# A change to a kernel

A Trainium2 kernel in raw Bass. Each change is traced through the code before it is run; then its result is given, and at the end why.

## The inputs

From the reference program:

~~~python
D_MODEL = 1024
BATCH = 1
SEQ = 1024
DEPTH = 1
CHUNK = 64
D_MIX = D_MODEL
D_CONV = D_MIX // 2
CONV_GROUPS = 8
CONV_WIDTH = 31
HEAD_DIM = 64
N_HEADS = (D_MIX - D_CONV) // HEAD_DIM
N_KV = 2
GROUP = N_HEADS // N_KV
WINDOW = 128
WINDOW_CHUNKS = WINDOW // CHUNK
IN_COLS = 2 * D_CONV + N_HEADS * HEAD_DIM + 2 * N_KV * HEAD_DIM
N_EXPERTS = 32
TOP_K = 4
D_FF = D_MODEL
SWIGLU_LIMIT = 7.0
SWIGLU_ALPHA = 1.702
EXPERT_BLOCK = 128
EPS = 1e-5
kernel_name = "hybrid_conformer_swa_sink_moe_block"
_drawn_inputs = setup_inputs
def setup_inputs(seed: int = 0) -> dict:
    key = jax.random.key(seed)
    ks = jax.random.split(key, 20)
    f32 = jnp.float32
    nrm = lambda k, shape, s: jax.random.normal(k, shape, f32) * s
    return {
        "x": nrm(ks[0], (BATCH, SEQ, D_MODEL), 1.0),
        "norm1_g": 1.0 + nrm(ks[1], (D_MODEL,), 0.02),
        "w_in": nrm(ks[2], (D_MODEL, IN_COLS), D_MODEL ** -0.5),
        "conv_w": nrm(ks[3], (CONV_WIDTH, D_CONV), CONV_WIDTH ** -0.5),
        "conv_b": nrm(ks[4], (D_CONV,), 0.02),
        "conv_ln_g": 1.0 + nrm(ks[5], (D_CONV,), 0.02),
        "conv_ln_b": nrm(ks[6], (D_CONV,), 0.02),
        "q_norm_g": 1.0 + nrm(ks[7], (HEAD_DIM,), 0.02),
        "k_norm_g": 1.0 + nrm(ks[8], (HEAD_DIM,), 0.02),
        "sinks": nrm(ks[9], (N_HEADS,), 1.0),
        "w_out": nrm(ks[10], (D_MIX, D_MODEL), D_MIX ** -0.5),
        "norm2_g": 1.0 + nrm(ks[11], (D_MODEL,), 0.02),
        "router_w": nrm(ks[12], (D_MODEL, N_EXPERTS), D_MODEL ** -0.5),
        "router_b": nrm(ks[13], (N_EXPERTS,), 0.01),
        "w1": nrm(ks[14], (N_EXPERTS, D_MODEL, 2 * D_FF), D_MODEL ** -0.5),
        "b1": nrm(ks[15], (N_EXPERTS, 2 * D_FF), 0.02),
        "w2": nrm(ks[16], (N_EXPERTS, D_FF, D_MODEL), D_FF ** -0.5),
        "b2": nrm(ks[17], (N_EXPERTS, D_MODEL), 0.02),
    }
def setup_inputs(seed=0):
    import zlib
    import numpy as np
    out = dict(_drawn_inputs(seed))
    spreads = {}
    factors = {'q_norm_g': 6.055, 'k_norm_g': 3.577, 'sinks': 4.121, 'b1': 5.498, 'b2': 6.289}
    for name, (base, spread) in spreads.items():
        noise = np.random.default_rng([zlib.crc32(name.encode()), seed]).standard_normal(out[name].shape)
        drawn = base * np.exp(spread * noise) if base else spread * noise
        out[name] = __import__('jax').numpy.asarray(drawn.astype(out[name].dtype))
    for name, factor in factors.items():
        out[name] = (out[name] * factor).astype(out[name].dtype)
    return out
~~~

## The kernel

This version passes the check below. Parts that the changes do not touch are left out, as marked.

~~~python
from contextlib import ExitStack
import numpy as np
import concourse.bass as bass
from concourse import mybir
P = 128
SEQ, D = 1024, 1024
NT = SEQ // P
KD = D // P
D_CONV, WIDTH = 512, 31
CT = D_CONV // P
PAD = WIDTH - 1
HD, NH, NKV = 64, 8, 2
GROUP = NH // NKV
QKV = NH * HD + 2 * NKV * HD
CHUNK = 64
WIN = 3 * CHUNK
# ... lines 17 to 23 stand in the diff
NEG = -1.0e30
HALF = 512
def hybrid_block(nc, x, norm1_g, w_in, conv_w, conv_b, conv_ln_g, conv_ln_b, q_norm_g, k_norm_g, sinks,
                 w_out, norm2_g, router_w, router_b, w1, b1, w2, b2, out):
    f32, bf16, i32, u32 = mybir.dt.float32, mybir.dt.bfloat16, mybir.dt.int32, mybir.dt.uint32
    ALU, ACT, AX = mybir.AluOpType, mybir.ActivationFunctionType, mybir.AxisListType
    ds = bass.ds
    x2 = x.rearrange("b s d -> (b s) d")
    out2 = out.rearrange("b s d -> (b s) d")
    rows_d = nc.dram_tensor("token_rows", [SEQ, ROW], f32, kind="Internal").ap()
    with ExitStack() as ctx:
        ctx.enter_context(nc.allow_non_contiguous_dma(reason="small constants"))
        def sb(name, shape, dt=f32):
            return ctx.enter_context(nc.sbuf_tensor(name, shape, dt))
        def sem(name):
            return ctx.enter_context(nc.semaphore(name))
        KW = 256
        arena = sb("arena", [P, 184 * KW + 192])
        def part(kib, *shape):
            at = int(kib * KW)
            n = int(np.prod(shape))
            flat = arena[:, at:at + n]
            if len(shape) == 1:
                return flat
            if len(shape) == 2:
                return flat.rearrange("p (a b) -> p a b", a=shape[0])
            return flat.rearrange("p (a b c) -> p a b c", a=shape[0], b=shape[1])
# ... lines 51 to 61 left out
        zeros = part(140, D)[0:2, :]
        onehot = part(152.5, 1024).bitcast(bf16).rearrange("p (t s) -> p t s", t=NT)
        qs = part(0, QKV - NKV * HD)
        sq = part(2.5, QKV - NKV * HD)
        qn = part(5, GROUP + 1, NKV, HD)
        qT = part(7.5, GROUP, P)
        S = part(9.5, NH, WIN)
        prob = part(15.5, NH, SLOTS)
        PTc = part(23.5, NH, P)
        PTp = part(27.5, NH, CHUNK)
        mask_first = part(29.5, WIN)
        mask_rest = part(30.25, WIN)
# ... lines 74 to 79 stand in the diff
        hb = part(96, 4, D)
        vrow = part(112, 2, ROW)
        zT = part(128, CT, PAD + SEQ)
        sqT = part(128, CT, SEQ)
        xh = part(128, 2, D)
        vT = part(136, KD, P)
        sqx = part(24, D)
        sigl = part(121, 2, HALF)
        hsq = part(121, D)
        cT = part(144.5, CT, SEQ)
        aT = part(160.5, CT, SEQ)
        xin = part(144.5, NT, D)
        kT = part(176.5, CHUNK + SEQ)
# ... lines 93 to 99 stand in the diff
        ones_f = sb("ones_f", [P, P])
        ones_ln = sb("ones_ln", [P, P])
        ones_b = sb("ones_b", [P, P], bf16)
# ... lines 103 to 108 left out
        cols = sb("cols", [P, 32 + CT * WIDTH])
        b1T = sb("b1T", [P, NE * 2 * MT])
        rw = sb("rw", [P, KD, NE])
# ... lines 112 to 134 left out
        nE = sb("nE", [P, NE])
        rka = sb("rka", [P, NT, NE])
        rkd = sb("rkd", [P, NT, NE])
# ... lines 138 to 150 stand in the diff
        G1, G2, CB, LG, LB, QG, KG, CW = 0, 8, 16, 20, 24, 28, 29, 32
        def col(c):
# ... lines 153 to 162 stand in the diff
        q_mm, kv_mm, q_ev, kv_ev = sem("q_mm"), sem("kv_mm"), sem("q_ev"), sem("kv_ev")
        hss, hrs, qn_ready = sem("hss"), sem("hrs"), sem("qn_ready")
        qt_mm, qt_ev, s_mm, s_ev = sem("qt_mm"), sem("qt_ev"), sem("s_mm"), sem("s_ev")
        m_ready, e_ready, p_ready = sem("m_ready"), sem("e_ready"), sem("p_ready")
        pt_mm, pt_ev, o_mm, o_ev = sem("pt_mm"), sem("pt_ev"), sem("o_mm"), sem("o_ev")
        conv_done, mean_mm, cen_done, csq_done, var_mm = (sem(n) for n in (
            "conv_done", "mean_mm", "cen_done", "csq_done", "var_mm"))
        lvar, lrs, cn_done, sil_act, mix_ready = (sem(n) for n in (
            "lvar", "lrs", "cn_done", "sil_act", "mix_ready"))
        wo_mm, h_ready, h_sq, h_rs, v_ready = (sem(n) for n in ("wo_mm", "h_ready", "h_sq", "h_rs", "v_ready"))
        vt_mm, vt_ev, lg_mm, lg_neg, eg_ready, gate_ready, mask_ready = (sem(n) for n in (
            "vt_mm", "vt_ev", "lg_mm", "lg_neg", "eg_ready", "gate_ready", "mask_ready"))
        gt_mm, gt_ev, b2_mm, h2_ready = sem("gt_mm"), sem("gt_ev"), sem("b2_mm"), sem("h2_ready")
        row_out = [sem(f"row_out{i}") for i in range(2)]
        h_out = [sem(f"h_out{i}") for i in range(4)]
        rank_mm, diag_ready, tab_mm, tab_ready = (sem(n) for n in ("rank_mm", "diag_ready", "tab_mm", "tab_ready"))
        w1_in = [sem(f"w1_in{c}") for c in range(4)]
        w2_in = [sem(f"w2_in{c}") for c in range(2)]
        oh_ready, idx_mm, idx_ready, gath_in = sem("oh_ready"), sem("idx_mm"), sem("idx_ready"), sem("gath_in")
        xt_mm, xt_ev, cur_ready = sem("xt_mm"), sem("xt_ev"), sem("cur_ready")
        hid_mm, hid_free, g1_ready, sg_ready, sg_free, act_ready = (sem(n) for n in (
            "hid_mm", "hid_free", "g1_ready", "sg_ready", "sg_free", "act_ready"))
        y_mm, yT_ev, yt_mm, yt_ev = sem("y_mm"), sem("yT_ev"), sem("yt_mm"), sem("yt_ev")
# ... lines 186 to 192 stand in the diff
            sp.wait_ge(gate_ready, t + 1)
            sp.dma_start(rows_d[t * P:(t + 1) * P, :], vrow[:, t % 2, :]).then_inc(row_out[t % 2], 16)
            sp.wait_ge(h2_ready, t + 1)
            sp.dma_start(out2[t * P:(t + 1) * P, :], hb[:, t % 4, :]).then_inc(h_out[t % 4], 16)
        def expert(w, e):
            return w[e] if isinstance(e, int) else w[ds(e, 1), :, :].rearrange("e a b -> (e a) b")
        def load_w1(sp, c, e):
            src = expert(w1, e)
            for side in range(2):
                lo = side * FF + c * 256
                sp.dma_start(w1_sb[:, :, lo:lo + 256],
                             src[:, lo:lo + 256].rearrange("(k p) n -> p k n", p=P)).then_inc(w1_in[c], 16)
        def load_w2(sp, c, e):
            src = expert(w2, e)
            sp.dma_start(w2_sb[:, :, c * HALF:(c + 1) * HALF],
                         src[:, c * HALF:(c + 1) * HALF].rearrange("(k p) n -> p k n", p=P)).then_inc(w2_in[c], 16)
        @block.sync
# ... lines 210 to 215 stand in the diff
                             ).then_inc(wcv_in, 16)
            sp.dma_start(w_qkv, w_in[:, 2 * D_CONV:].rearrange("(k p) n -> p k n", p=P)).then_inc(wqkv_in, 16)
            sp.wait_ge(glu_mm, 2 * CT)
            sp.dma_start(w_o[:, 0:CT, :], w_out[0:D_CONV, :].rearrange("(k p) n -> p k n", p=P)).then_inc(wo_in, 16)
            for g in range(NKV):
                lo = D_CONV + g * GROUP * HD
                sp.dma_start(w_o[g * HD:(g + 1) * HD, CT:KD, :],
                             w_out[lo:lo + GROUP * HD, :].rearrange("(j p) n -> p j n", p=HD)).then_inc(wo_in, 16)
            sp.wait_ge(pt_ev, 3 * NT)
            sp.wait_ge(o_mm, NT)
            sp.wait_ge(z_ready, 2 * CT)
            for c in range(4):
                load_w1(sp, c, 0)
            sp.wait_ge(var_mm, 2)
            sp.dma_start(b2_sb, b2).then_inc(b2_in, 16)
            for t in range(NT):
                if t >= 2:
                    sp.wait_ge(h_ready, t - 1)
                sp.dma_start(xh[:, t % 2, :], x2[t * P:(t + 1) * P, :]).then_inc(xh_in[t % 2], 16)
# ... lines 235 to 238 left out
            sp.wait_ge(wo_mm, 2 * NT)
            for c in range(2):
                load_w2(sp, c, 0)
            sp.wait_ge(tab_ready, 1)
            n_pass = sp.value_load(tabI[0:1, 128:129], min_val=NE, max_val=QMAX)
            with sp.Fori(1, n_pass) as q:
                e = sp.value_load(tabI[0:1, ds(q, 1)], min_val=0, max_val=NE - 1)
                for c in range(4):
                    sp.wait_ge(hid_mm, q * MT + (2 * c + 2 - MT))
                    load_w1(sp, c, e)
# ... lines 249 to 254 stand in the diff
            for h in range(2):
                pool.indirect_dma_start(out=gath[:, h, :], out_offset=None, in_=rows_d,
                                        in_offset=bass.IndirectOffsetOnAxis(ap=idx_next[:, h:h + 1], axis=0)
                                        ).then_inc(gath_in, 16)
# ... lines 259 to 264 stand in the diff
            def link(ins):
                own[0] += 1
                ins.then_inc(pool_own, 1)
                pool.wait_ge(pool_own, own[0])
            def rsqrt_mean(dst, src, n, done):
                w = src.shape[-1]
                link(pool.tensor_scalar(src, src, 1.0 / n, EPS, ALU.mult, ALU.add))
                pool.tensor_tensor(dst, src, mhalf[:, 0:w], ALU.pow).then_inc(done, 1)
            link(pool.memset(ident[:], 0.0))
            link(pool.affine_select(out=ident[:], in_=ident[:], compare_op=ALU.not_equal, fill=1.0, base=0,
                                    pattern=[[-1, P]], channel_multiplier=1))
            pool.sem_inc(ident_ready, 1)
# ... lines 277 to 284 left out
            link(pool.affine_select(out=tri_b[:], in_=ones_b[:], compare_op=ALU.is_gt, fill=0.0, base=0,
                                    pattern=[[1, P]], channel_multiplier=-1))
# ... lines 287 to 289 left out
            for lo, base, step in ((0, 2 * CHUNK - 1, -1), (CHUNK, -CHUNK, 1)):
                link(pool.affine_select(out=mask_rest[lo:lo + CHUNK, :], in_=mask_rest[lo:lo + CHUNK, :],
                                        compare_op=ALU.is_ge, fill=NEG, base=base, pattern=[[step, WIN]],
                                        channel_multiplier=0))
            link(pool.affine_select(out=mask_first, in_=mask_rest, compare_op=ALU.is_ge, fill=NEG, base=-CHUNK,
                                    pattern=[[1, WIN]], channel_multiplier=0))
            for dst, pattern, cm in ((iota_s[:], [[1, SLOTS]], 0), (iota_e[:], [[1, NE]], 0),
                                     (tokcode[:, :, 0], [[1, NT]], 0), (tokcode[:, :, 1], [[0, NT]], 1),
# ... lines 298 to 303 stand in the diff
                c, h = divmod(i, 2)
                pool.tensor_tensor(zT[:, c, PAD + h * HALF:PAD + (h + 1) * HALF], sigb[:, i % 2, :],
# ... lines 306 to 311 stand in the diff
                    pool.wait_ge(qn_ready, s)
                rsqrt_mean(rs[:, 1, 0:10], ss[:, 1, 0:10], HD, hrs)
# ... lines 314 to 318 left out
            gather(pool, 1)
            for i in range(4):
# ... lines 321 to 326 stand in the diff
                tier = pool.value_load(tabI[0:1, ds(q + 64, 1)])
                pool.wait_ge(cur_ready, q + 1)
                pool.wait_ge(xt_mm, q * 4 + 4)
# ... lines 330 to 346 stand in the diff
            for m in range(MT):
                a.wait_ge(g1_ready, q8 + m + 1)
                a.wait_ge(sg_free, q8 + m + 1)
                a.activation(sg[:, m % 2, 0:n], g1[:, m % 2, 0:n], ACT.Sigmoid, scale=ALPHA).then_inc(sg_ready, 1)
            def take_yT(d):
                a.wait_ge(y_mm, q8 + d + 1)
                a.activation(yT[:, d, 0:n], bank[2 + d % 2][:, 0:n], ACT.Copy).then_inc(yT_ev, 1)
            def take_y(b):
                a.wait_ge(yt_mm, q2 + b + 1)
# ... lines 356 to 362 stand in the diff
                                    scale=gate_cur[0:w, 0:1])
                if n > P:
                    last = a.activation(ytok[0:n - P, 1, lo:lo + HALF], bank[7][0:n - P, :], ACT.Copy,
                                        scale=gate_cur[0:n - P, 1:2])
                last.then_inc(yt_ev, 1)
            for d in range(6):
                take_yT(d)
            take_y(0)
            take_yT(6)
            take_yT(7)
            take_y(1)
        @block.scalar
        def _(a):
            own = [0]
            def link(ins):
                own[0] += 1
                ins.then_inc(act_own, 1)
# ... lines 380 to 403 stand in the diff
                a.wait_ge(ut_mm, g + 1)
                a.activation(uT[:, k, h * HALF:(h + 1) * HALF], bank[6][:], ACT.Copy, scale=col(G1 + k)
                             ).then_inc(ut_act, 1)
            for i in range(2 * CT):
                a.wait_ge(glu_mm, i + 1)
                if i >= 2:
# ... lines 410 to 415 stand in the diff
                a.activation(sq[:, 0:HALF], bank[4][:], ACT.Square).then_inc(q_ev, 1)
            def take_kv(s):
# ... lines 418 to 420 left out
                a.activation(qs[:, HALF:HALF + P], bank[5][:, 0:P], ACT.Copy)
                a.activation(sq[:, HALF:HALF + P], bank[5][:, 0:P], ACT.Square)
                a.activation(vv[:, s, :], bank[5][:, P:2 * P], ACT.Copy).then_inc(kv_ev, 1)
            def take_qT(s):
                a.wait_ge(qt_mm, s + 1)
                a.activation(qT, bank[6][:].rearrange("p (j q) -> p j q", j=GROUP), ACT.Copy, scale=col(QG))
                a.activation(kT[:, CHUNK + s * P:CHUNK + (s + 1) * P], bank[7][:, 0:P], ACT.Copy, scale=col(KG)
                             ).then_inc(qt_ev, 1)
# ... lines 429 to 433 left out
            def take_PT(s):
                for g in range(NKV):
                    a.wait_ge(pt_mm, 3 * s + g + 1)
                    a.activation(PTc[:, g * GROUP:(g + 1) * GROUP, :],
                                 bank[g][:].rearrange("p (j q) -> p j q", j=GROUP), ACT.Copy).then_inc(pt_ev, 1)
                a.wait_ge(pt_mm, 3 * s + 3)
                a.activation(PTp, bank[2][:].rearrange("p (j q) -> p j q", j=NH), ACT.Copy).then_inc(pt_ev, 1)
# ... lines 441 to 467 left out
            for i in range(2 * CT):
# ... lines 469 to 472 left out
                src = cT[:, c, h * HALF:(h + 1) * HALF]
                a.activation(sigl[:, i % 2, :], src, ACT.Sigmoid, bias=col(LB + c), scale=col(LG + c))
                a.activation(src, src, ACT.Identity, bias=col(LB + c), scale=col(LG + c)).then_inc(sil_act, 1)
# ... lines 476 to 481 left out
            def take_vT(t):
                if t >= 1:
                    a.wait_ge(lg_mm, t)
                for b in range(2):
                    a.wait_ge(vt_mm, 2 * t + b + 1)
                    a.activation(vT[:, 4 * b:4 * b + 4, :], bank[4 + b][:].rearrange("p (k q) -> p k q", k=4),
                                 ACT.Copy).then_inc(vt_ev, 1)
            def gate_exp(t):
                a.wait_ge(lg_neg, t + 1)
                a.activation(eg[:], lg[:], ACT.Exp, bias=gs[:, 0:1]).then_inc(eg_ready, 1)
            def take_GT(t):
                a.wait_ge(gt_mm, t + 1)
                a.activation(GT[:], bank[7][0:NE, 0:P], ACT.Copy).then_inc(gt_ev, 1)
# ... lines 495 to 504 left out
            a.sem_inc(yT_ev, 2)
            a.wait_ge(tab_ready, 1)
# ... lines 507 to 515 stand in the diff
            q32 = v.snap(q * OWN)
            own = [0]
            def link(ins):
                own[0] += 1
                ins.then_inc(dve_loop, 1)
                v.wait_ge(dve_loop, q32 + own[0])
            link(v.tensor_copy(b1c[:], b1T[:, ds(e * (2 * MT), 2 * MT)]))
            def hidden_a(m):
# ... lines 524 to 529 left out
                v.tensor_scalar(l1[:, r, 0:n], bank[r][:, SLOTS:SLOTS + n], b1c[:, MT + m:MT + m + 1], LIMIT + 1.0,
                                ALU.add, ALU.min).then_inc(hid_free, 1)
            def hidden_b(m):
# ... lines 533 to 535 left out
                v.tensor_tensor(tt[:, r, 0:n], g1[:, r, 0:n], sg[:, r, 0:n], ALU.mult).then_inc(dve_loop, 1)
                v.wait_ge(dve_loop, q32 + own[0])
                v.sem_inc(sg_free, 1)
                v.scalar_tensor_tensor(act[:, m, 0:n], l1[:, r, 0:n], 1.0 - LIMIT, tt[:, r, 0:n], ALU.max, ALU.mult
                                       ).then_inc(act_ready, 1)
            hidden_a(0)
            for m in range(1, MT):
                hidden_a(m)
                hidden_b(m - 1)
                if m == 1:
                    link(prep(rank[:, :, ds(e_next, 1)].rearrange("p t o -> p (t o)"), baseB[:, ds(q + 1, 1)]))
# ... lines 547 to 553 stand in the diff
                    v.sem_inc(cur_ready, 1)
                if m == 4:
                    v.wait_ge(idx_mm, q + 2)
                    first, second = take_idx()
                    link(first)
                    second().then_inc(idx_ready, 1)
            hidden_b(MT - 1)
# ... lines 561 to 563 left out
            v.sem_inc(dve_loop, OWN - own[0])
        @block.vector
        def _(v):
            own = [0]
            def link(ins):
                own[0] += 1
                ins.then_inc(dve_own, 1)
                v.wait_ge(dve_own, own[0])
            for t in range(NT):
                v.wait_ge(xrs, t + 1)
                v.tensor_scalar(xin[:, t, :], xin[:, t, :], rs[:, 0, t:t + 1], None, ALU.mult).then_inc(u_ready, 1)
# ... lines 575 to 599 stand in the diff
                                         ALU.mult, ALU.add))
                else:
                    link(v.scalar_tensor_tensor(cT[:, c, :], zT[:, c, j:j + SEQ], col(CW + c * WIDTH + j),
                                                cT[:, c, :], ALU.mult, ALU.add))
            def some_taps(n):
                for c, j in taps[:n]:
                    tap(c, j)
                del taps[:n]
            def norm_qk(s):
# ... lines 609 to 619 left out
                v.tensor_tensor(qn[:, GROUP], qs[:, HALF:HALF + P].rearrange("p (g d) -> p g d", g=NKV),
                                r[:, NH:10].unsqueeze(2).to_broadcast([P, NKV, HD]), ALU.mult).then_inc(qn_ready, 1)
            def softmax_a(s):
# ... lines 623 to 625 left out
                for b in range(4):
                    v.wait_ge(s_mm, 4 * s + b + 1)
                    ins = v.scalar_tensor_tensor(S[:, 2 * b:2 * b + 2, :],
                                                 bank[b][:, 0:2 * WIN].rearrange("p (h w) -> p h w", h=2),
                                                 HD ** -0.5, m, ALU.mult, ALU.add)
                    ins.then_inc(s_ev, 1)
                v.wait_ge(s_ev, 4 * s + 4)
                link(v.tensor_reduce(mx[:], S, AX.X, ALU.max))
# ... lines 634 to 636 left out
            def softmax_b(s):
                v.wait_ge(e_ready, s + 1)
                link(v.tensor_tensor(den[:], den[:], es[:], ALU.add))
                link(v.reciprocal(rden[:], den[:]))
                if s >= 1:
# ... lines 642 to 660 stand in the diff
                t_ = cT[:, c, h * HALF:(h + 1) * HALF]
                v.tensor_tensor(t_, t_, bank[6 + h][:], ALU.subtract).then_inc(cen_done, 1)
            for h in range(2):
                v.wait_ge(var_mm, h + 1)
                v.tensor_scalar_add(rln[:, h, :], bank[6 + h][:], EPS).then_inc(lvar, 1)
            for i in range(2 * CT):
                h, c = divmod(i, CT)
# ... lines 668 to 671 left out
                v.tensor_tensor(t_, t_, rln[:, h, :], ALU.mult).then_inc(cn_done, 1)
            for i in range(2 * CT):
# ... lines 674 to 676 left out
                v.tensor_tensor(t_, t_, sigl[:, i % 2, :], ALU.mult).then_inc(mix_ready, 1)
# ... lines 678 to 692 left out
            def route(t):
# ... lines 694 to 700 left out
                for k in range(1, TOPK):
                    dst = Mf[:, t, :] if k == TOPK - 1 else mk[:, k % 2, :]
# ... lines 703 to 709 left out
                v.tensor_scalar(vrow[:, t % 2, D:ROW], gg[:], gs[:, 2:3], None, ALU.mult).then_inc(gate_ready, 1)
# ... lines 711 to 732 left out
            def prep(ranks, base):
                return v.tensor_scalar(r8[:], ranks, base, None, ALU.subtract)
            def one_hots():
# ... lines 736 to 741 left out
            def take_idx():
# ... lines 743 to 753 left out
            for i in range(5):
                k = 1 << i
                link(v.tensor_tensor(cum[:, (i + 1) % 2, 16:], cum[:, i % 2, 16:], cum[:, i % 2, 16 - k:16 + NE - k],
                                     ALU.add))
            last_pass = cum[:, 1, 16:]
            link(v.tensor_scalar(tb[:, 0, :], last_pass, qcol[:], None, ALU.is_le))
            link(v.tensor_tensor(tb[:, 1, :], tb[:, 0, :], last_pass, ALU.mult))
            v.tensor_reduce(tc[:, 0:1], tb[:, 0, :], AX.X, ALU.add)
            link(v.tensor_reduce(tc[:, 1:2], tb[:, 1, :], AX.X, ALU.max))
            link(v.tensor_scalar(tb[:, 0, :], iota_e[:], tc[:, 0:1], None, ALU.is_equal))
            link(v.tensor_tensor(tb[:, 1, :], tb[:, 0, :], nE[:], ALU.mult))
            v.tensor_reduce(tc[:, 2:3], tb[:, 1, :], AX.X, ALU.add)
# ... lines 766 to 778 stand in the diff
            v.tensor_copy(tabI[:, 0:128], bank[1][:, 0:128])
            v.tensor_copy(baseB[:], bank[1][:, 128:192])
            v.tensor_copy(tabI[:, 128:129], last_pass[:, NE - 1:NE]).then_inc(tab_ready, 1)
            def take_xT(before, i):
                v.wait_ge(xt_mm, before + i + 1)
                for k in (2 * i, 2 * i + 1):
                    last = v.tensor_scalar(xT[:, k, :], bank[6][:, (k % 2) * SLOTS:(k % 2 + 1) * SLOTS],
                                           col(G2 + k), None, ALU.mult)
                last.then_inc(xt_ev, 1)
            for i in range(4):
                take_xT(0, i)
            v.sem_inc(hid_free, 2)
            v.sem_inc(sg_free, 2)
# ... lines 792 to 794 left out
            n_pass = v.value_load(tabI[0:1, 128:129], min_val=NE, max_val=QMAX)
            with v.Fori(0, n_pass) as q:
# ... lines 797 to 805 stand in the diff
            q16, q32 = pe.snap(q * 16 + 16), pe.snap(q * 32 + 32)
            pe.wait_ge(xt_ev, q4)
            for m in range(MT):
# ... lines 809 to 811 left out
                for side in range(2):
                    lo = side * FF + m * P
# ... lines 814 to 861 left out
            down(6, range(MT))
            trans_y(4)
            trans_x(q4, 3)
            down(7, range(MT))
            trans_y(5)
            trans_y(6)
            trans_y(7)
        @block.tensor
# ... lines 870 to 882 stand in the diff
                if k == 0:
                    pe.wait_ge(u_ready, 4 * (h + 1))
                if g >= 2:
                    pe.wait_ge(ut_act if g % 2 == 0 else ut_dve, g // 2)
                for t in range(4):
                    last = pe.transpose(bank[6 + g % 2][:, t * P:(t + 1) * P], xin[:, 4 * h + t, k * P:(k + 1) * P],
                                        ident[:])
                last.then_inc(ut_mm, 1)
            pe.wait_ge(wcv_in, 32)
            for i in range(2 * CT):
                c, h = divmod(i, 2)
                if i < 2:
                    pe.wait_ge(ut_act, KD // 2 * (h + 1))
                    pe.wait_ge(ut_dve, KD // 2 * (h + 1))
                if i >= 2:
                    pe.wait_ge(glu_ev, 2 * (i - 1))
                for side in range(2):
                    for k in range(KD):
                        lo = side * D_CONV + c * P
# ... lines 902 to 907 stand in the diff
                    pe.wait_ge(cols_done, 1)
                else:
                    pe.wait_ge(q_ev, s)
                for k in ks:
                    last = mm(bank[4][:], uT[:, k, s * P:(s + 1) * P], w_qkv[:, k, 0:HALF], start=k == 0,
                              stop=k == KD - 1)
                if KD - 1 in ks:
                    last.then_inc(q_mm, 1)
# ... lines 916 to 922 stand in the diff
                    last = mm(bank[5][:, 0:2 * P], uT[:, k, s * P:(s + 1) * P], w_qkv[:, k, HALF:QKV], start=k == 0,
                              stop=k == KD - 1)
                last.then_inc(kv_mm, 1)
            def trans_q(s):
                pe.wait_ge(qn_ready, s + 1)
                if s >= 1:
                    pe.wait_ge(qt_ev, s)
# ... lines 930 to 932 left out
                pe.transpose(bank[7][:, 0:P], flat[:, GROUP, :], ident[:]).then_inc(qt_mm, 1)
            def scores(s):
                pe.wait_ge(qt_ev, s + 1)
                if s == 0:
                    pe.wait_ge(glu_ev, 4 * CT)
# ... lines 938 to 970 left out
            for s in ATTN:
# ... lines 972 to 974 left out
                if s + 1 < NT:
                    proj_q(s + 1, range(KD - 2))
                if s >= 1:
                    trans_p(s - 1)
                if s + 1 < NT:
                    proj_q(s + 1, [KD - 2, KD - 1])
# ... lines 981 to 986 stand in the diff
                if part_ == 0:
                    if t == 0:
                        pe.wait_ge(wo_in, 48)
# ... lines 990 to 993 left out
                for b in range(2):
                    for i in range(CT):
                        src = (aT if part_ == 0 else cT)[:, i, t * P:(t + 1) * P]
                        k = i + (CT if part_ == 0 else 0)
                        last = mm(bank[2 * (t % 2) + b][:], src, w_o[:, k, b * HALF:(b + 1) * HALF],
# ... lines 999 to 1014 stand in the diff
            def trans_gates(u):
                pe.wait_ge(gate_ready, u + 1)
                pe.wait_ge(lvar, 2)
                pe.transpose(bank[7][0:NE, 0:P], vrow[:, u % 2, D:ROW], ident[:]).then_inc(gt_mm, 1)
# ... lines 1019 to 1028 left out
            for t in range(NT + 1):
# ... lines 1030 to 1047 left out
                if t < NT:
                    if t == 0:
                        pe.wait_ge(mix_ready, CT)
                    if t == NT // 2:
                        pe.wait_ge(mix_ready, 2 * CT)
# ... lines 1053 to 1075 left out
            def slots_to_tokens(n):
# ... lines 1077 to 1082 left out
            def trans_x(before, i):
# ... lines 1084 to 1094 left out
            mm(bank[1][:, 0:192], ones_f[:], diag[:].rearrange("p a b -> p (a b)"), start=True, stop=True
               ).then_inc(tab_mm, 1)
            pe.wait_ge(gath_in, 32)
            for i in range(4):
                trans_x(0, i)
            pe.wait_ge(h2_ready, NT)
            pe.wait_ge(tab_ready, 1)
# ... lines 1102 to 1110 stand in the diff
    import concourse.bacc as bacc
    from concourse.bass_utils import run_bass_kernel_spmd
    nc = bacc.Bacc("TRN2", target_bir_lowering=False, num_devices=1)
# ... lines 1114 to 1122 left out
~~~

## The check

Each version is built for the chip and then run in the instruction-level simulator with its race detector on. The run must end, and the outputs must be finite and agree with the reference within bounds. A version can fail by a data race, a semaphore race, a deadlock, NaN or inf, wrong values, a read of memory that it has not written, or a refusal by the build. The simulator fills memory that was never written with NaN and refuses most reads of bytes that still belong to an earlier tile. The race detector takes semaphore waits and drains, with what follows from them, as order. Queue order serves between TensorE's matmuls and transposes, except in the row-tile case below; on another engine it does not order a compute instruction's write after an earlier compute instruction's read, whatever the distance. It also counts as data races, when nothing orders them, two engines on one PSUM bank and 32-partition quadrant, reads included; two matmuls from different row tiles of one tiling mode into one bank and quadrant; and two Pool instructions in which different Q7 cores both read or both write the same 16 partitions, the cores being counted from each operand's start partition. A wait on an engine's compute instruction covers its earlier compute instructions. Most reads of SBUF or PSUM bytes last written under another tensor's name are refused, padding included.

## Change 1, to the kernel above

~~~diff
--- before.py
+++ after.py
@@ -17,7 +17,7 @@
 NE, TOPK, FF = 32, 4, 1024
 MT = FF // P
 SLOTS = 256
-TIERS = [80, 96, 112, 120, 128, 136, 144, 152, 160, 176, 192, 256]
+TIERS = [96, 104, 112, 120, 128, 136, 144, 152, 160, 168, 176, 192, 216, 256]
 QMAX = NE + SEQ * TOPK // SLOTS
 ROW = D + NE
 LIMIT, ALPHA, EPS = 7.0, 1.702, 1e-5
@@ -74,6 +74,7 @@
         w_qkv = part(32, KD, QKV)
         sigb = part(56, 2, HALF)
         valb = part(60, 2, HALF)
+        tapped = [part(9.5, SEQ), part(23.5, SEQ)]
         w_cv = part(64, KD, 2 * D_CONV)
         w_o = part(64, KD, D)
         uT = part(96, KD, SEQ)
@@ -93,7 +94,7 @@
         vv = part(176.5 + 4.25, NT, P)
         rows30 = part(56, P)
         rows_cw = part(56.5, D_CONV)
-        rows_b1 = part(58.5, 4, P)
+        rows_b1 = part(13.5, 4, P)
         b2_sb = part(140, D)[0:NE, :]
         rln = part(96, 2, HALF)
         ident = sb("ident", [P, P])
@@ -138,13 +139,15 @@
         rank = sb("rank", [P, NT, NE])
         cum = sb("cum", [P, 2, 16 + NE])
         tb = sb("tb", [P, 3, NE])
-        tc = sb("tc", [P, 16])
+        tc = sb("tc", [P, 8])
+        limits = sb("limits", [P, len(TIERS) - 1])
         diag = sb("diag", [P, 3, 64])
         tabI = sb("tabI", [P, 144], i32)
         baseB = sb("baseB", [P, 64])
         r8 = sb("r8", [P, NT])
         idf = sb("idf", [P, 4])
         idx_next = sb("idx_next", [P, 2], i32)
+        first_rows = sb("first_rows", [2, 2], i32)
         idx_cur = sb("idx_cur", [P, 2], i32)
         gate_cur = sb("gate_cur", [P, 2])
         b1c = sb("b1c", [P, 2 * MT])
@@ -153,10 +156,12 @@
             return cols[:, c:c + 1]
         bank = [ctx.enter_context(nc.psum_tensor(f"bank{b}", [P, HALF], f32)) for b in range(8)]
         x_in = [sem(f"x_in{t}") for t in range(NT)]
-        wcv_in, wqkv_in, wo_in, small_in = sem("wcv_in"), sem("wqkv_in"), sem("wo_in"), sem("small_in")
+        wcv_in, wqkv_in, wo_in = sem("wcv_in"), sem("wqkv_in"), sem("wo_in")
+        tap_ready, tap_added = sem("tap_ready"), sem("tap_added")
+        rows_in, small_in = sem("rows_in"), sem("small_in")
         xh_in = [sem(f"xh_in{i}") for i in range(2)]
         b2_in, ident_ready, consts = sem("b2_in"), sem("ident_ready"), sem("consts")
-        cols_mm, cols_done = sem("cols_mm"), sem("cols_done")
+        cols_mm, cols_done, b1_mm, b1_done = sem("cols_mm"), sem("cols_done"), sem("b1_mm"), sem("b1_done")
         xsq, xss, xrs, u_ready = sem("xsq"), sem("xss"), sem("xrs"), sem("u_ready")
         ut_mm, ut_act, ut_dve = sem("ut_mm"), sem("ut_act"), sem("ut_dve")
         glu_mm, glu_ev, z_ready = sem("glu_mm"), sem("glu_ev"), sem("z_ready")
@@ -186,7 +191,9 @@
         added = [sem(f"added{i}") for i in range(2)]
         pool_past = sem("pool_past")
         dve_own, act_own, pool_own, dve_loop = sem("dve_own"), sem("act_own"), sem("pool_own"), sem("dve_loop")
-        N_SMALL = 14
+        FIRST_TAPS = [(1 + 5 * max(i - 2, 0), 1 + 5 * max(i - 1, 0)) for i in range(2 * CT)]
+        assert FIRST_TAPS[-1][1] == WIDTH
+        N_ROWS, N_SMALL = 10, 4
         ATTN = range(NT)
         block = ctx.enter_context(nc.Block())
         def store_rows(sp, t):
@@ -210,6 +217,7 @@
         def _(sp):
             for t in range(NT):
                 sp.dma_start(xin[:, t, :], x2[t * P:(t + 1) * P, :]).then_inc(x_in[t], 16)
+            sp.wait_ge(rows_in, 16 * N_ROWS)
             for h in range(2):
                 sp.dma_start(w_cv[:, 4 * h:4 * h + 4, :],
                              w_in[512 * h:512 * h + 512, 0:2 * D_CONV].rearrange("(k p) n -> p k n", p=P)
@@ -249,6 +257,15 @@
                 for c in range(2):
                     sp.wait_ge(y_mm, q * KD + (4 * c + 4 - KD))
                     load_w2(sp, c, e)
+        def by_tier(eng, tier, body, lo=0, hi=len(TIERS)):
+            if hi - lo == 1:
+                body(TIERS[lo])
+                return
+            mid = (lo + hi) // 2
+            with eng.If(tier < mid):
+                by_tier(eng, tier, body, lo, mid)
+            with eng.Else():
+                by_tier(eng, tier, body, mid, hi)
         def gather(pool, n):
             pool.wait_ge(idx_ready, n)
             pool.sem_inc(pool_past, 1)
@@ -259,6 +276,12 @@
         def add_rows(pool, h, n, rows=None):
             pool.indirect_dma_start(out=out2, out_offset=bass.IndirectOffsetOnAxis(ap=idx_cur[0:n, h:h + 1], axis=0),
                                     in_=ytok[0:n, h, :] if rows is None else rows, in_offset=None, compute_op=ALU.add).then_inc(added[h], 16)
+        def add_pass(pool, n):
+            add_rows(pool, 0, min(n, P))
+            if n > P:
+                add_rows(pool, 1, n - P)
+            else:
+                add_rows(pool, 1, 2, zeros)
         @block.gpsimd
         def _(pool):
             own = [0]
@@ -298,6 +321,9 @@
                                      (tokid[:], [[P, NT]], 1), (qcol[:], [[0, 1]], 1)):
                 link(pool.iota(dst, pattern=pattern, base=0, channel_multiplier=cm,
                                allow_small_or_imprecise_dtypes=True))
+            for i, n in enumerate(TIERS[:-1]):
+                pool.memset(limits[:, i:i + 1], float(n))
+            link(pool.iota(first_rows[:], pattern=[[2, 2]], base=0, channel_multiplier=1))
             pool.sem_inc(consts, 1)
             def glu(i):
                 pool.wait_ge(glu_ev, 2 * (i + 1))
@@ -306,6 +332,11 @@
                                    valb[:, i % 2, :], ALU.mult).then_inc(z_ready, 1)
             for i in range(2 * CT):
                 glu(i)
+                for j in range(*FIRST_TAPS[i]):
+                    pool.wait_ge(tap_ready, j + 1)
+                    if j >= 2:
+                        pool.wait_ge(tap_added, j - 1)
+                    pool.tensor_tensor(cT[:, 0, :], cT[:, 0, :], tapped[j % 2], ALU.add).then_inc(tap_added, 1)
             for s in range(NT):
                 pool.wait_ge(hss, s + 1)
                 if s >= 1:
@@ -321,6 +352,9 @@
                 pool.wait_ge(h_out[i], 16 * (NT // 4))
             pool.wait_ge(b2_mm, NT)
             link(pool.memset(zeros, 0.0))
+            for i in range(2):
+                pool.indirect_dma_start(out=out2, out_offset=bass.IndirectOffsetOnAxis(ap=first_rows[:, i:i + 1], axis=0),
+                                        in_=zeros, in_offset=None, compute_op=ALU.add).then_inc(added[i], 16)
             pool.wait_ge(tab_ready, 1)
             n_pass = pool.value_load(tabI[0:1, 128:129], min_val=NE, max_val=QMAX)
             with pool.Fori(0, n_pass) as q:
@@ -330,17 +364,11 @@
                 gather(pool, q + 2)
                 pool.wait_ge(yt_ev, q * 2 + 2)
                 for i in range(2):
-                    pool.wait_ge(added[i], q * 16)
+                    pool.wait_ge(added[i], q * 16 + 16)
                 pool.sem_inc(pool_past, 1)
-                for i, n in enumerate(TIERS):
-                    with pool.If(tier == i):
-                        add_rows(pool, 0, min(n, P))
-                        if n > P:
-                            add_rows(pool, 1, n - P)
-                        else:
-                            add_rows(pool, 1, 2, zeros)
+                by_tier(pool, tier, lambda n: add_pass(pool, n))
             for i in range(2):
-                pool.wait_ge(added[i], n_pass * 16)
+                pool.wait_ge(added[i], n_pass * 16 + 16)
         def act_pass(a, q, n):
             q8 = a.snap(q * 8)
             q2 = a.snap(q * 2)
@@ -356,7 +384,7 @@
                 if b == 0:
                     a.wait_ge(cur_ready, q + 1)
                     for i in range(2):
-                        a.wait_ge(added[i], q * 16)
+                        a.wait_ge(added[i], q * 16 + 16)
                 lo = b * HALF
                 w = min(n, P)
                 last = a.activation(ytok[0:w, 0, lo:lo + HALF], bank[4 + b][0:w, :], ACT.Copy,
@@ -380,24 +408,26 @@
                 a.wait_ge(act_own, own[0])
             def rows(v, n):
                 return v.rearrange("(r c) -> r c", r=n)
-            small = [(rows30[0:8, :], rows(norm1_g, 8)), (rows30[8:16, :], rows(norm2_g, 8)),
-                     (rows30[16:20, :], rows(conv_b, 4)), (rows30[20:24, :], rows(conv_ln_g, 4)),
-                     (rows30[24:28, :], rows(conv_ln_b, 4)),
-                     (rows30[28:29, 0:HD], rows(q_norm_g, 1)), (rows30[28:29, HD:P], rows(q_norm_g, 1)),
-                     (rows30[29:30, 0:HD], rows(k_norm_g, 1)), (rows30[29:30, HD:P], rows(k_norm_g, 1)),
-                     (rows_cw[0:WIDTH, :], conv_w),
-                     (rows_b1, b1.rearrange("e (m c) -> (e m) c", c=P).rearrange("(g r) c -> r g c", r=P)),
+            as_rows = [(rows30[0:8, :], rows(norm1_g, 8)), (rows30[8:16, :], rows(norm2_g, 8)),
+                       (rows30[16:20, :], rows(conv_b, 4)), (rows30[20:24, :], rows(conv_ln_g, 4)),
+                       (rows30[24:28, :], rows(conv_ln_b, 4)),
+                       (rows30[28:29, 0:HD], rows(q_norm_g, 1)), (rows30[28:29, HD:P], rows(q_norm_g, 1)),
+                       (rows30[29:30, 0:HD], rows(k_norm_g, 1)), (rows30[29:30, HD:P], rows(k_norm_g, 1)),
+                       (rows_cw[0:WIDTH, :], conv_w)]
+            small = [(rows_b1, b1.rearrange("e (m c) -> (e m) c", c=P).rearrange("(g r) c -> r g c", r=P)),
                      (rw[:], router_w.rearrange("(k p) e -> p k e", p=P)),
                      (sink[:], rows(sinks, 1).to_broadcast([P, NH])),
                      (rb[:], rows(router_b, 1).to_broadcast([P, NE]))]
-            assert len(small) == N_SMALL
-            for dst, src in small:
-                a.dma_start(dst, src).then_inc(small_in, 16)
+            assert len(as_rows) == N_ROWS and len(small) == N_SMALL
+            for dst, src in as_rows:
+                a.dma_start(dst, src).then_inc(rows_in, 16)
             for t in range(NT):
                 a.wait_ge(x_in[t], 16)
                 if t >= 1:
                     a.wait_ge(xss, t)
                 a.activation(sqx, xin[:, t, :], ACT.Square, accum_out=ss[:, 0, t:t + 1]).then_inc(xss, 1)
+            for dst, src in small:
+                a.dma_start(dst, src).then_inc(small_in, 16)
             a.wait_ge(cols_done, 1)
             for g in range(0, 2 * KD, 2):
                 h, k = divmod(g, KD)
@@ -410,6 +440,15 @@
                     a.wait_ge(z_ready, i - 1)
                 a.activation(sigb[:, i % 2, :], bank[2 * (i % 2) + 1][:], ACT.Sigmoid).then_inc(glu_ev, 1)
                 a.activation(valb[:, i % 2, :], bank[2 * (i % 2)][:], ACT.Copy).then_inc(glu_ev, 1)
+                for j in range(*FIRST_TAPS[i]):
+                    z = zT[:, 0, j:j + SEQ]
+                    if j == 1:
+                        a.wait_ge(z_ready, 2)
+                        a.activation(cT[:, 0, :], zT[:, 0, 0:SEQ], ACT.Identity, scale=col(CW), bias=col(CB)
+                                     ).then_inc(tap_ready, 1)
+                    if j >= 3:
+                        a.wait_ge(tap_added, j - 2)
+                    a.activation(tapped[j % 2], z, ACT.Copy, scale=col(CW + j)).then_inc(tap_ready, 1)
             def take_q(s):
                 a.wait_ge(q_mm, s + 1)
                 a.activation(qs[:, 0:HALF], bank[4][:], ACT.Copy)
@@ -507,9 +546,7 @@
             n_pass = a.value_load(tabI[0:1, 128:129], min_val=NE, max_val=QMAX)
             with a.Fori(0, n_pass) as q:
                 tier = a.value_load(tabI[0:1, ds(q + 64, 1)])
-                for i, n in enumerate(TIERS):
-                    with a.If(tier == i):
-                        act_pass(a, q, n)
+                by_tier(a, tier, lambda n: act_pass(a, q, n))
         OWN = 32
         def dve_pass(v, q, n, e, e_next, prep, one_hots, take_idx, take_xT):
             q8 = v.snap(q * 8)
@@ -547,7 +584,7 @@
                     one_hots()
                 if m == 3:
                     for i in range(2):
-                        v.wait_ge(added[i], q * 16)
+                        v.wait_ge(added[i], q * 16 + 16)
                     v.wait_ge(gath_in, q * 32 + 32)
                     v.tensor_copy(idx_cur[:], idx_next[:])
                     link(v.tensor_copy(gate_cur[:], gath[:, :, ds(e + D, 1)].rearrange("p h o -> p (h o)")))
@@ -575,25 +612,22 @@
                 if t == 0:
                     v.wait_ge(cols_mm, 1)
                     v.tensor_copy(cols[:, 0:30], bank[4][:, 0:30])
-                    v.tensor_copy(cols[:, CW:CW + CT * WIDTH], bank[4][:, CW:CW + CT * WIDTH])
-                    link(v.tensor_copy(b1T[:], bank[5][:]))
-                    b1v = b1T[:].rearrange("p (e s) -> p e s", e=NE)
-                    v.tensor_scalar_add(b1v[:, :, MT:], b1v[:, :, MT:], 1.0)
-                    for k in range(KD):
-                        last = v.tensor_scalar(rw[:, k, :], rw[:, k, :], col(G2 + k), None, ALU.mult)
-                    last.then_inc(cols_done, 1)
+                    v.tensor_copy(cols[:, CW:CW + CT * WIDTH], bank[4][:, CW:CW + CT * WIDTH]).then_inc(cols_done, 1)
+            v.wait_ge(cols_done, 1)
             for g in range(1, 2 * KD, 2):
                 h, k = divmod(g, KD)
                 v.wait_ge(ut_mm, g + 1)
                 v.tensor_scalar(uT[:, k, h * HALF:(h + 1) * HALF], bank[7][:], col(G1 + k), None, ALU.mult
                                 ).then_inc(ut_dve, 1)
-            taps = [(c, j) for c in range(2) for j in range(WIDTH)]
-            taps += [(c, j) for j in range(WIDTH) for c in (2, 3)]
+            v.wait_ge(b1_mm, 1)
+            link(v.tensor_copy(b1T[:], bank[5][:]))
+            b1v = b1T[:].rearrange("p (e s) -> p e s", e=NE)
+            v.tensor_scalar_add(b1v[:, :, MT:], b1v[:, :, MT:], 1.0)
+            for k in range(KD):
+                last = v.tensor_scalar(rw[:, k, :], rw[:, k, :], col(G2 + k), None, ALU.mult)
+            last.then_inc(b1_done, 1)
+            taps = [(c, j) for c in range(1, CT) for j in range(WIDTH)]
             def tap(c, j):
-                def link(ins):
-                    own[0] += 1
-                    ins.then_inc(dve_own, 1)
-                    v.wait_ge(dve_own, own[0] if c < 2 else own[0] - 1)
                 if j == 0:
                     v.wait_ge(z_ready, 2 * (c + 1))
                     link(v.tensor_scalar(cT[:, c, :], zT[:, c, 0:SEQ], col(CW + c * WIDTH), col(CB + c),
@@ -642,19 +676,20 @@
                     v.wait_ge(pt_mm, 3 * s)
                 v.tensor_tensor(prob[:, :, CHUNK:], S, rden[:].unsqueeze(2).to_broadcast([P, NH, WIN]), ALU.mult
                                 ).then_inc(p_ready, 1)
-            some_taps(2 * WIDTH)
+            some_taps(WIDTH + 18)
             norm_qk(0)
+            v.wait_ge(tap_added, WIDTH - 1)
             for s in ATTN:
-                some_taps(2)
+                some_taps(1)
                 if s + 1 < NT:
                     norm_qk(s + 1)
+                if s + 1 == NT:
+                    some_taps(len(taps))
+                    v.sem_inc(conv_done, 1)
                 softmax_a(s)
                 some_taps(2)
                 softmax_b(s)
-                some_taps(3)
-            some_taps(len(taps))
-            v.wait_ge(dve_own, own[0])
-            v.sem_inc(conv_done, 1)
+                some_taps(2)
             for i in range(2 * CT):
                 h, c = divmod(i, CT)
                 v.wait_ge(mean_mm, h + 1)
@@ -766,13 +801,10 @@
             link(v.tensor_tensor(tc[:, 3:4], qcol[:], tc[:, 1:2], ALU.subtract))
             link(v.tensor_scalar_mul(tc[:, 3:4], tc[:, 3:4], float(SLOTS)))
             link(v.tensor_tensor(tc[:, 4:5], tc[:, 2:3], tc[:, 3:4], ALU.subtract))
-            link(v.tensor_scalar(tc[:, 5:6], tc[:, 4:5], float(TIERS[0]), None, ALU.is_gt))
-            for i in range(1, len(TIERS) - 1):
-                link(v.scalar_tensor_tensor(tc[:, 5 + i:6 + i], tc[:, 4:5], float(TIERS[i]), tc[:, 4 + i:5 + i],
-                                            ALU.is_gt, ALU.add))
-            tier_col = 5 + len(TIERS) - 2
+            link(v.tensor_scalar(tb[:, 0, 0:len(TIERS) - 1], limits[:], tc[:, 4:5], None, ALU.is_lt))
+            link(v.tensor_reduce(tc[:, 5:6], tb[:, 0, 0:len(TIERS) - 1], AX.X, ALU.add))
             link(v.tensor_scalar_min(tc[:, 0:1], tc[:, 0:1], float(NE - 1)))
-            for i, c in enumerate((0, tier_col, 3)):
+            for i, c in enumerate((0, 5, 3)):
                 last = v.tensor_scalar(diag[:, i, :], ident[:, 0:64], tc[:, c:c + 1], None, ALU.mult)
             last.then_inc(diag_ready, 1)
             v.wait_ge(tab_mm, 1)
@@ -797,9 +829,7 @@
                 tier = v.value_load(tabI[0:1, ds(q + 64, 1)])
                 e = v.value_load(tabI[0:1, ds(q, 1)])
                 e_next = v.value_load(tabI[0:1, ds(q + 1, 1)])
-                for i, n in enumerate(TIERS):
-                    with v.If(tier == i):
-                        dve_pass(v, q, n, e, e_next, prep, one_hots, take_idx, take_xT)
+                by_tier(v, tier, lambda n: dve_pass(v, q, n, e, e_next, prep, one_hots, take_idx, take_xT))
         def pe_pass(pe, q, n, slots_to_tokens, trans_x):
             mm = pe.matmul
             q2, q4, q8 = pe.snap(q * 2), pe.snap(q * 4 + 4), pe.snap(q * 8)
@@ -870,13 +900,11 @@
         def _(pe):
             mm = pe.matmul
             pe.wait_ge(ident_ready, 1)
-            pe.wait_ge(small_in, 16 * N_SMALL)
+            pe.wait_ge(rows_in, 16 * N_ROWS)
             pe.transpose(bank[4][:, 0:30], rows30[0:30, :], ident[0:30, 0:30])
             for c in range(CT):
-                pe.transpose(bank[4][:, CW + c * WIDTH:CW + (c + 1) * WIDTH], rows_cw[0:WIDTH, c * P:(c + 1) * P],
-                             ident[0:WIDTH, 0:WIDTH])
-            for g in range(4):
-                last = pe.transpose(bank[5][:, g * P:(g + 1) * P], rows_b1[:, g, :], ident[:])
+                last = pe.transpose(bank[4][:, CW + c * WIDTH:CW + (c + 1) * WIDTH], rows_cw[0:WIDTH, c * P:(c + 1) * P],
+                                    ident[0:WIDTH, 0:WIDTH])
             last.then_inc(cols_mm, 1)
             for g in range(2 * KD):
                 h, k = divmod(g, KD)
@@ -902,6 +930,11 @@
                         last = mm(bank[2 * (i % 2) + side][:], w_cv[:, k, lo:lo + P], uT[:, k, h * HALF:(h + 1) * HALF],
                                   start=k == 0, stop=k == KD - 1)
                 last.then_inc(glu_mm, 1)
+                if i == 1:
+                    pe.wait_ge(small_in, 16 * N_SMALL)
+                    for g in range(4):
+                        last = pe.transpose(bank[5][:, g * P:(g + 1) * P], rows_b1[:, g, :], ident[:])
+                    last.then_inc(b1_mm, 1)
             def proj_q(s, ks=range(KD)):
                 if s == 0:
                     pe.wait_ge(wqkv_in, 16)
@@ -916,7 +949,7 @@
             def proj_kv(s):
                 if s == 0:
                     pe.wait_ge(wqkv_in, 16)
-                    pe.wait_ge(cols_done, 1)
+                    pe.wait_ge(b1_done, 1)
                 else:
                     pe.wait_ge(kv_ev, s)
                 for k in range(KD):
@@ -981,6 +1014,16 @@
                 if s >= 1:
                     weigh_v(s - 1)
                 scores(s)
+            def channel_sum(src, ready, done):
+                for h in range(2):
+                    ready(h)
+                    for c in range(CT):
+                        last = mm(bank[6 + h][:], ones_ln[:], src[:, c, h * HALF:(h + 1) * HALF], start=c == 0,
+                                  stop=c == CT - 1)
+                    last.then_inc(done, 1)
+            pe.wait_ge(consts, 1)
+            pe.wait_ge(conv_done, 1)
+            channel_sum(cT, lambda h: pe.wait_ge(qt_ev, NT), mean_mm)
             trans_p(NT - 1)
             weigh_v(NT - 1)
             def out_half(t, part_):
@@ -999,16 +1042,6 @@
                                   start=part_ == 0 and i == 0, stop=part_ == 1 and i == CT - 1)
                     if part_ == 1:
                         last.then_inc(wo_mm, 1)
-            def channel_sum(src, ready, done):
-                for h in range(2):
-                    ready(h)
-                    for c in range(CT):
-                        last = mm(bank[6 + h][:], ones_ln[:], src[:, c, h * HALF:(h + 1) * HALF], start=c == 0,
-                                  stop=c == CT - 1)
-                    last.then_inc(done, 1)
-            pe.wait_ge(consts, 1)
-            pe.wait_ge(conv_done, 1)
-            channel_sum(cT, lambda h: pe.wait_ge(qt_ev, NT), mean_mm)
             out_half(0, 0)
             channel_sum(sqT, lambda h: pe.wait_ge(csq_done, CT * (h + 1)), var_mm)
             out_half(1, 0)
@@ -1102,9 +1135,7 @@
             n_pass = pe.value_load(tabI[0:1, 128:129], min_val=NE, max_val=QMAX)
             with pe.Fori(0, n_pass) as q:
                 tier = pe.value_load(tabI[0:1, ds(q + 64, 1)])
-                for i, n in enumerate(TIERS):
-                    with pe.If(tier == i):
-                        pe_pass(pe, q, n, slots_to_tokens, trans_x)
+                by_tier(pe, tier, lambda n: pe_pass(pe, q, n, slots_to_tokens, trans_x))
 _INS = ["x", "norm1_g", "w_in", "conv_w", "conv_b", "conv_ln_g", "conv_ln_b", "q_norm_g", "k_norm_g", "sinks",
         "w_out", "norm2_g", "router_w", "router_b", "w1", "b1", "w2", "b2"]
 def kernel(**inputs):
~~~

### Trace

1. Hunks in order.
   - `TIERS` grows from 12 to 14 values.
   - `tapped` is placed at KiB 9.5 and 23.5. `rows_b1` moves from 58.5 to 13.5.
   - `tc` shrinks to 8 columns. `limits` and `first_rows` are new.
   - Semaphores `tap_ready`, `tap_added`, `rows_in`, `b1_mm`, `b1_done` are new, as are `FIRST_TAPS` and the split 10 + 4 of small DMAs.
   - SP waits `rows_in` before `w_cv`.
   - `by_tier` and `add_pass` are added.
   - Pool writes `limits` and `first_rows`, adds the taps of conv tile 0, and issues two zero adds. Every `added` wait gains 16.
   - ACT splits its DMAs and makes the taps.
   - DVE splits the column copies, keeps tiles 1 to 3, and moves `conv_done`.
   - The tier count becomes a compare and a reduce.
   - PE moves the `rows_b1` transposes behind glu 1, and the mean sum ahead of `trans_p(NT - 1)`.

2. Arena bytes. `tapped[0]` is KiB 9.5 to 13.5, `rows_b1` 13.5 to 15.5, and `tapped[1]` 23.5 to 27.5. `S` covers 9.5 to 15.5, `PTc` 23.5 to 27.5, `sqx` 24 to 28. `qT` ends at 9.5, `prob` spans 15.5 to 23.5, and the masks begin at 29.5. Among the printed placements, the overlaps are therefore `S`, `PTc` and `sqx`.

3. Can `sqx` meet `tapped[1]`? Both are ACT writes. ACT reaches the taps after `glu_mm` 3, which follows `ut_mm`, `u_ready`, `xrs` and `xss`. Ordered. Can `S` overwrite a tap still being read? DVE runs `v.wait_ge(tap_added, WIDTH - 1)` before `softmax_a(0)`, and Pool makes 30 increments for j = 1..30. It also waited `b1_mm`, so PE has read `rows_b1`. `PTc` follows `pt_mm`, behind `p_ready` from DVE. All closed.

4. `FIRST_TAPS` by hand: i=0 and i=1 give (1,1), empty; i=2 (1,6); i=3 (6,11); i=4 (11,16); i=7 (26,31). The assert holds.
   - ACT at j=1 waits `z_ready` 2, writes `cT[:,0]` (`tap_ready` 1), then `tapped[1]` (`tap_ready` 2).
   - Pool j=1 waits 2 and sees both.
   - j=2: ACT writes `tapped[0]`, count 3. Pool waits 3 and `tap_added` 1, which orders its own read of `cT`.
   - j=3: ACT waits `tap_added` 1, so Pool has read `tapped[1]`.
   - j=30: ACT waits 28, the add of j=28, which used the same slot.

5. Is there a cycle between ACT and Pool? At i=2 ACT increments `glu_ev` to 6 before its taps, so `glu(2)` runs and Pool enters j=1..5. ACT at j=5 needs `tap_added` 3, which needs `tap_ready` 4, already given. At i=3 ACT waits `z_ready` 2 and then `tap_added` 4. At i=7 it waits `z_ready` 6. No cycle. Both engines use SBUF only, and the Pool operands all start at partition 0, so a core meets only its own partitions.

6. Does `cT[:,0]` hit live `xin[:,0]`, both at 144.5? ACT has waited `glu_mm` 3; PE issues that after all 16 transpose groups. `cols` is ready by `cols_done`. The left pad of `zT` is written in lines not printed; nothing printed changes its writer.

7. Column preparation. The ten row DMAs raise `rows_in` to 160, which PE waits for before `bank[4]`. DVE raises `cols_done` on its second copy, which covers the first, then waits for it. `proj_q(0)` waits the same before reusing bank 4. ACT puts its glu output over the rows at KiB 56 only after `glu_mm` 1.

8. Bank 5. After glu 1, PE waits `small_in` 64. ACT issues those four DMAs after its squares, with no dependence on glu. DVE waits `b1_mm` after all its `ut_dve` increments, so glu is not held. `b1_mm` also covers the `rw` DMA, since PE waited for all four. `b1_done` rides on the last `rw` scale and covers the `b1T` copy; `proj_kv(0)` waits for it. Closed.

9. DVE taps: 3 x 31 = 93. Before the loop 50 are taken, one of them inside `norm_qk(0)`, then 6 per step: 92 before s=7, 93 after one more, and none remaining before `conv_done`. Every tap now uses the full `link`, so the last has completed when `v.sem_inc(conv_done, 1)` runs. Tile 0 is covered by `tap_added` 30.

10. Early mean sum. At s=7 PE issues `scores(7)`, then waits `conv_done`. DVE gives that before `softmax_a(7)`, so there is no cycle. `ready` waits `qt_ev` 8, meaning ACT has emptied banks 6 and 7. The sums stay there until `cen_done`, while `trans_p(7)` and `weigh_v(7)` follow. ACT reads the transposes from banks 0 to 2. The bank of `weigh_v` is on lines left out and cannot be checked; no printed line puts it in 6 or 7.

11. Does the moved sum harm data? `sqT` overlays `zT`, and centring follows `mean_mm`, hence every tap. ACT's reads of `zT` precede `tap_added` 30.

12. Tier count. Pool memsets 13 columns of `limits`, with a linked iota behind them, before `consts`. `limits < count` summed gives 0 to 13. For a count of 104: only 96 is below, giving index 1 and n=104. For 256: 13, n=256. `tb[:, 0]` was last read by the linked multiply; both new ops are linked. `tc` is used up to column 5, inside 8.

13. `by_tier`: hi=14 splits at 7, then 3 or 10, with leaves each taken once; all four compute paths and Pool agree. The largest partial second half is 216 - 128 = 88 rows, inside `ytok`. Whether raw `Else()` pairs correctly after nested blocks is builder behaviour that the Trainium skill does not say.

14. Zero adds. `first_rows` is p + 2i: rows 0,1 and 2,3, disjoint. They follow all `h_out` waits and the linked memset of `zeros`, itself behind `b2_mm`. Each raises `added[i]` to 16. Pass 0 waits 16, pass q waits 16q+16, and the end waits 16 n_pass + 16. The DMA page of the Trainium skill ("DMA: Bandwidth & Descriptors") warns that accumulates on the same bytes lose updates; pass 0 waits for both first, so the warning is met. ACT and DVE use the same thresholds, and Pool issues the adds before entering its loop, so nothing hangs.

15. Weighing. No fault follows from a printed line. The riskiest new access is the reuse of `tapped` and `cT[:,0]` between ACT and Pool, closed by `a.wait_ge(tap_added, j - 2)` and `pool.wait_ge(tap_added, j - 1)`. What remains open is the hidden bank of `weigh_v` and the `Else` form. The forecast is a pass.

Verdict before the run: it passes the check (chance of passing: 80 in 100).

### Result

The version passed the check.

## Why change 1 passed

A near version failed with a data race:

~~~text
RaceCondition: Single-core race (core 0)
WRITE(arena) without proper synchronization with prior op WRITE(arena) that updates small_in to 16, but this WRITE only waited on small_in >= 0. The prior op is SDMA packets on HWDGE queue of Activation (qActDynamicHW) engines 0,1,2,3,4,5,6,7,8,9,10,11,12,13,14,15 (#10 on engine 0).
Prior Instruction I-754 : ACT DMACopy out=[dt.float32@arena_set+14976:[[47296, 128], [128, 4], [1, 128]]] in=[dt.float32@in_b1_set:[[128, 128], [16384, 4], [1, 128]]] queue=qActDynamicHW mode=Copy oob_is_err=True cce_op=AluOpType.bypass single_packet=False ant_dge_precooked=True  update:S[small_in]+=16
[cut]
~~~

From that version to this one:

~~~diff
--- before.py
+++ after.py
@@ -95,5 +95,5 @@
         rows30 = part(56, P)
         rows_cw = part(56.5, D_CONV)
-        rows_b1 = part(58.5, 4, P)
+        rows_b1 = part(13.5, 4, P)
         b2_sb = part(140, D)[0:NE, :]
         rln = part(96, 2, HALF)
~~~

The easiest place to break was `rows_b1`. The change issues its DMA after the ACT squares, and PE first waits for it, with `pe.wait_ge(small_in, 16 * N_SMALL)`, after glu 1. ACT's glu evacuations wait for `glu_mm`, `cols_done` and, later, `z_ready`. For i = 0 and 1 none of these implies `small_in`.

At KiB 58.5 to 60.5 the rows would lie under `sigb[:, 1]` (58 to 60) and the start of `valb[:, 0]` (60 to 62). The near version's message names the `b1` DMA at element 14976, which is 58.5 x 256, and a later write that "only waited on small_in >= 0". The second instruction is cut; likely it is one of those two ACT writes.

`rows_b1 = part(13.5, 4, P)` puts the rows at 13.5 to 15.5. Beside them `tapped[0]` ends at 13.5, and the printed later writer there is `S`. DVE reaches `S` only after `v.wait_ge(b1_mm, 1)`, so the DMA has landed and PE has read it.

The old kernel was safe at 58.5 because PE waited for all of `small_in` before `cols_mm`, hence before `cols_done`, which ACT awaits.

The DMA page of the Trainium skill gives the full semaphore count as the sign that data has landed. A chip run of either version: not run.

The trace in hindsight. The forecast was right. Steps 2, 3 and 8 decide it: they place `rows_b1` at 13.5 to 15.5, find `S` over it, and close that with `b1_mm`. They never say why 58.5 would fail, and step 15 names the `tapped` reuse as the riskiest access instead.

Step 13 is false in "all four compute paths and Pool agree": `by_tier` is called on ACT, DVE and PE, three paths, and on Pool.

Step 10 left the bank of `weigh_v` to unprinted lines, step 6 the pad of `zT`, and step 13 left `Else()` to the builder. The pass settles these for the simulator.

To carry over. When a DMA and the wait for it are moved later than other loads they used to share a semaphore with, list every buffer overlaying its destination and check that each writer there still waits, directly or through another semaphore, for that DMA.
